# A change to a kernel

A Trainium2 kernel in raw Bass. Each change is traced through the code before it is run; then its result is given, and at the end why.

## The inputs

From the reference program:

~~~python
D_MODEL = 1024
BATCH = 1
SEQ = 256
DEPTH = 2
A_HEADS = 16
A_KV_HEADS = 4
A_HEAD_DIM = 64
A_REP = A_HEADS // A_KV_HEADS
IDX_HEADS = 8
IDX_DIM = 64
IDX_TOPK_MAX = 256
Q_BLOCK = 128
A_Q = A_HEADS * A_HEAD_DIM
A_KV = A_KV_HEADS * A_HEAD_DIM
A_IN = A_Q + 2 * A_KV + IDX_HEADS * IDX_DIM + IDX_DIM + IDX_HEADS
A_SPLITS = (A_Q, A_Q + A_KV, A_Q + 2 * A_KV, A_Q + 2 * A_KV + IDX_HEADS * IDX_DIM,
            A_Q + 2 * A_KV + IDX_HEADS * IDX_DIM + IDX_DIM)
B_HEADS = 4
B_DK = D_MODEL // 2 // B_HEADS
B_DV = D_MODEL // B_HEADS
B_GATE_RANK = 16
B_GATE_TAU = 16.0
B_CHUNK = 64
B_QK = B_HEADS * B_DK
B_V = B_HEADS * B_DV
B_IN = 2 * B_QK + 2 * B_V + B_GATE_RANK
B_SPLITS = (B_QK, 2 * B_QK, 2 * B_QK + B_V, 2 * B_QK + 2 * B_V)
D_FF = 4 * D_MODEL
ROPE_THETA = 500000.0
ROT_DIM = A_HEAD_DIM // 4
LN_EPS = 1e-5
RMS_EPS = 1e-6
DN_ALPHA = (2 * DEPTH) ** 0.25
DN_BETA = (8 * DEPTH) ** -0.25
N_A_LAYERS = (DEPTH + 1) // 2
N_B_LAYERS = DEPTH // 2
DEPTH_2 = 1
def setup_inputs(seed=0):
    out = dict(first_inputs(seed))
    for name, value in second_inputs(seed + 1).items():
        if name != "x":
            out[name + "_2"] = value
    return out
def setup_inputs(seed=0):
    import zlib
    import numpy as np
    out = dict(_drawn_inputs(seed))
    spreads = {}
    factors = {'b_b_a': 4.426,
     'b_g_norm': 8.0,
     'b_fgt_2': 32.856,
     'lam_q1_2': 4.431,
     'lam_k1_2': 3.186,
     'lam_k2_2': 2.822,
     'diff_norm_2': 2.768,
     'b_glu_2': 7.302,
     'conv_dw_b_2': 3.971,
     'conv_ln_g_2': 2.797,
     'conv_ln_b_2': 8.0,
     'b_gate_2': 8.0,
     'ffn_dw_b_2': 3.892}
    for name, (base, spread) in spreads.items():
        noise = np.random.default_rng([zlib.crc32(name.encode()), seed]).standard_normal(out[name].shape)
        drawn = base * np.exp(spread * noise) if base else spread * noise
        out[name] = __import__('jax').numpy.asarray(drawn.astype(out[name].dtype))
    for name, factor in factors.items():
        out[name] = (out[name] * factor).astype(out[name].dtype)
    return out
~~~

## The kernel

This version passes the check below. Parts that the changes do not touch are left out, as marked.

~~~python
import numpy as np
import concourse.bass as bass
from concourse import mybir
from concourse.alu_op_type import AluOpType as ALU
from contextlib import ExitStack
P = 128
S = 256
D = 1024
DB = D // P
RING = 4
UT = 16
UW = UT * P
AHEAD = 3
NEG = -1.0e30
TAKEN = -3.0e38
TOPK = min(256, S // 4)
ALPHA = 4 ** 0.25
CONV_K = 31
CPAD = CONV_K - 1
FB = 22
VECTORS = [("ln_mix_g", 16), ("ln_mix_b", 16), ("ln_mlp_g", 16), ("ln_mlp_b", 16), ("b_b_a", 4), ("b_g_norm", 2),
           ("norm_mix_pre_2", 8), ("norm_mix_post_2", 8), ("norm_x_pre_2", 8), ("norm_x_post_2", 8),
# ... lines 23 to 25 left out
COL = {}
for _name, _n in VECTORS:
    COL[_name] = sum(n for m, n in VECTORS[:len(COL)])
NV = sum(n for _, n in VECTORS)
UNITS = [("iq", 2), ("k", 1), ("v", 1), ("q", 4), ("ao", 4),
# ... lines 31 to 38 left out
COUNT = dict(UNITS)
U0 = {}
NU = 0
# ... lines 42 to 44 left out
GLA_FILL = {1: ("gr", 0), 3: ("gr", 1)}
def plan():
    job, last, n = {}, {}, [0]
    def add(name, i=0, unit=None, banks=1):
        job[name, i] = n[0]
        n[0] += banks
        if unit:
            last[U0[unit] + i] = n[0] - 1
    def units(name, count, banks=1):
        for i in range(count):
            add(name, i, name, banks)
    def norm(name, mean=False):
        if mean:
            add(name + "_mean")
        add(name + "_sq"); add(name + "_rstd")
# ... lines 60 to 64 left out
    for i in range(4):
        add("rope", 4 + i)
    units("ao", 4); norm("ln0", True)
    for layer in range(2):
        for half in range(2):
            units(f"up{layer}{half}", 8); units(f"dn{layer}{half}", 8)
        norm(f"ln{2 * layer + 1}", True)
        if layer == 0:
            units("gq", 2); units("gk", 2); add("alow"); add("gate_a", 0); add("gate_a", 1)
# ... lines 74 to 82 left out
            add("gla_sq"); add("gla_rstd", 0); add("gla_rstd", 1)
            units("go", 4); norm("ln2", True)
    norm("pre_mix")
    units("aq", 2); add("fg")
# ... lines 87 to 102 left out
JOB, LAST = plan()
CONSTS = [("ident", P), ("ones", S), ("causal", S), ("chunk", S), ("perm", P), ("level", 7 * 64), ("scan", S),
          ("inv", 1), ("rot", 1), ("norot", 1), ("ln_eps", 1), ("rms_eps", 1), ("one", 1), ("zero", 1)]
CC = {}
for _name, _n in CONSTS:
    CC[_name] = sum(n for m, n in CONSTS[:len(CC)])
NC = sum(n for _, n in CONSTS)
def shape_constants():
    c = np.zeros((P, NC), np.float32)
    def put(name, a):
        c[:, CC[name]:CC[name] + a.shape[1]] = a
    i = np.arange(P)
    put("ident", np.eye(P))
    put("ones", np.ones((P, S)))
    put("causal", np.concatenate([np.zeros((P, P)), np.where(i[None] <= i[:, None], 0.0, NEG)], 1))
# ... lines 118 to 141 left out
def build(nc, units_d, x_d, mem_d, pos_d, vec_d, const_d, narrow_a_d, narrow_b_d, narrow_f_d, w_a2_d, b_fgt_d, lam_d, out_d):
    f32, f32r = mybir.dt.float32, mybir.dt.float32r
    i32 = mybir.dt.int32
    ACT, AX = mybir.ActivationFunctionType, mybir.AxisListType
    ctx = ExitStack()
    with ctx:
        def sem(name):
            return ctx.enter_context(nc.semaphore(name))
        def sbuf(name, shape, dt=f32, where=ctx):
            return where.enter_context(nc.sbuf_tensor(name, shape, dt))
# ... lines 152 to 164 left out
        def const(name, a=0, b=None):
            n = dict(CONSTS)[name]
            return consts[:, CC[name] + a:CC[name] + (n if b is None else b)]
        def vcol(name, i=0):
            return vec[:, COL[name] + i:COL[name] + i + 1]
        ident, ones = const("ident"), const("ones", 0, P)
        lg = [sbuf(f"lg{i}", [P, 2, S]) for i in range(2)]
        pr = [sbuf(f"pr{i}", [P, 2, S]) for i in range(2)]
# ... lines 173 to 177 left out
        def stage(*tensors):
            with ExitStack() as own:
                return [sbuf(t[0], t[1], t[2] if len(t) > 2 else f32, own) for t in tensors]
# ... lines 181 to 213 left out
        lin = [ctx.enter_context(nc.psum_tensor(f"lin{i}", [P, 2, S], f32)) for i in range(RING)]
        att = [ctx.enter_context(nc.psum_tensor(f"att{i}", [P, 512], f32)) for i in range(4)]
# ... lines 216 to 228 left out
        pT_psum, pT_sb, pv_psum, o_done = sem("pT_psum"), sem("pT_sb"), sem("pv_psum"), sem("o_done")
# ... lines 230 to 240 left out
        ff_conv, ff_tanh, ff_y, ff_hi, ff_lo = sem("ff_conv"), sem("ff_tanh"), sem("ff_y"), sem("ff_hi"), sem("ff_lo")
        dve_step, act_step = sem("dve_step"), sem("act_step")
        def counts(events):
            n, out = 0, {}
            for name, k in events:
                out[name] = n
                n += k
            return out
        SPLIT = counts([(e, 4) for e in ("x", "ao", "mlp0", "gla", "go", "mlp1", "mix", "out", "mem", "xq")] + [("xo", 2), ("ffn", 4)])
        NORMED = counts([("ln0", 4), ("ln1", 4), ("ln2", 4), ("ln3", 4), ("post_mix", 4), ("post_x", 4), ("post_ffn", 4)])
        SCALED = counts([(e, 3) for e in ("ln0", "ln1", "ln2", "ln3", "pre_mix", "mem", "pre_x", "pre_ffn")])
        CENTERED = counts([(e, 3) for e in ("ln0", "ln1", "ln2", "ln3", "conv")])
        SQUARED = counts([("ln0", 4), ("ln1", 4), ("ln2", 4), ("ln3", 4), ("pre_mix", 4), ("conv", 2), ("mem", 4),
                          ("post_mix", 4), ("pre_x", 4), ("post_x", 4), ("pre_ffn", 4), ("post_ffn", 4)])
        INV = counts([(e, 1) for e in ("ln0", "ln1", "gla", "ln2", "ln3", "pre_mix", "ya", "conv", "mem", "post_mix", "pre_x",
                                       "post_x", "pre_ffn", "post_ffn")])
        SUMMED = {"ln0": 0, "ln1": 8, "ln2": 16, "ln3": 24}
        def per(n, g, step):
            return n if g is None else n + g * step
        def evacuated(eng, j, g=None):
            eng.wait_ge(evac[j % RING], per(j // RING + 1, g, 1))
        def filled(eng, j, g=None):
            eng.wait_ge(job_done, per(j + 1, g, RING))
        class Chain:
            def __init__(self, eng, s):
                self.eng, self.sem, self.n, self.g, self.step = eng, s, 0, None, 0
            def link(self, ins):
                ins.then_inc(self.sem, 1)
                self.n += 1
                self.eng.wait_ge(self.sem, per(self.n, self.g, self.step))
            def enter(self, g, step):
                self.g, self.step, self.first = g, step, self.n
            def leave(self, times):
                assert self.n - self.first == self.step, (self.n - self.first, self.step)
                self.n, self.g = self.first + times * self.step, None
        UNITS_ATT = [("A", i, None) for i in range(16)] + [("D", j, t) for j in range(4) for t in range(2)] \
            + [("F", i, None) for i in range(8)] + [("X", j, None) for j in range(4)]
        ATT0 = {k: [u[0] for u in UNITS_ATT].index(k) for k in "ADFX"}
        def att_keys(u, m):
            k, i, t = UNITS_ATT[u]
            return {"X": S, "D": P * ((t or 0) + 1)}.get(k, P * (m + 1))
        def att_blocks(u):
            return [(m, b) for m in range(1 if UNITS_ATT[u][0] == "D" else 2) for b in range(att_keys(u, m) // P)]
        def att_rows(u):
            k, i, t = UNITS_ATT[u]
            return slice(64 * (i % 2), 64 * (i % 2) + 64) if k in "AF" else slice(0, P)
        def att_cols(u):
            k, i, t = UNITS_ATT[u]
            return slice(P * t, P * t + P) if k == "D" else slice(0, S)
        def att_out(u):
            k, i, t = UNITS_ATT[u]
            return {"A": qT, "D": aqT, "F": fqT, "X": xqT}[k][att_rows(u), i // 2 if k in "AF" else i, att_cols(u)]
        def att_scores(u, m):
            bank, at = (m, 0) if UNITS_ATT[u][0] == "D" else (u % 2, S * m)
            return att[bank][:, at:at + att_keys(u, m)]
        def free_after(u, kinds):
            return u - 1 if u and UNITS_ATT[u][0] in kinds and UNITS_ATT[u - 1][0] in kinds else u
        block = ctx.enter_context(nc.Block())
        @block.sync
        def _(sp):
            def load(u, g=None):
                if u >= RING:
                    sp.wait_ge(lo_ready, per(u - RING + 1, g, RING))
                sp.dma_start(raw[u % RING][:], units_d[per(u, g, RING)]).then_inc(raw_full[u % RING], 16)
            load(0)
            sp.dma_start(h[:], x_d).then_inc(x_loaded, 16)
            for u in range(1, RING):
                load(u)
            with sp.Fori(0, NU // RING - 1) as g:
                for u in range(RING, 2 * RING):
                    load(u, g)
            for u in range(NU // RING * RING, NU):
                load(u)
            for c in range(4):
                sp.wait_ge(normed, NORMED["post_ffn"] + c + 1)
                sp.dma_start(out_d[:, 2 * c:2 * c + 2, :], h[:, 2 * c:2 * c + 2, :]).then_inc(out_stored, 16)
            sp.wait_ge(out_stored, 64)
        @block.gpsimd
        def _(pool):
            def low_part(u, g=None):
                pool.wait_ge(hi_ready, per(u + 1, g, RING))
                nc.gpsimd.tensor_tensor(wlo[u % RING][:], raw[u % RING][:], whi[u % RING][:].bitcast(f32), ALU.subtract).then_inc(lo_ready, 1)
            pool.wait_ge(lo_ready, 1)
            for u in range(1, RING):
                low_part(u)
            with pool.Fori(0, NU // RING - 1) as g:
                for u in range(RING, 2 * RING):
                    low_part(u, g)
            for u in range(NU // RING * RING, NU):
                low_part(u)
        @block.tensor
        def _(pe):
            mm = nc.tensor.matmul
            def bank(j, g=None):
                if j >= RING:
                    evacuated(pe, j - RING, g)
                return lin[j % RING]
            def three(out, w, a, first, last):
                mm(out, w[0], a[0], start=first, stop=False)
                mm(out, w[0], a[1], start=False, stop=False)
                return mm(out, w[1], a[0], start=False, stop=last)
            def tile(u, i, n=1):
                return (whi[u % RING][:, i * P:(i + n) * P], wlo[u % RING][:, i * P:(i + n) * P])
            def arrived(u, g=None):
                pe.wait_ge(lo_ready, per(u + 1, g, RING))
            def unit_up(u, j, g=None):
                arrived(u, g)
                o = bank(j, g)
                for m in range(2):
                    for k in range(DB):
                        last = three(o[:, m, :], tile(u, m * DB + k), (xh[:, k, :], xl[:, k, :]), k == 0, k == DB - 1)
                last.then_inc(job_done, 1)
            def unit_first(u, j, event):
                arrived(u)
                o = bank(j)
                for c in range(4):
                    have(event, c + 1)
                    for m in range(2):
                        for k in (2 * c, 2 * c + 1):
                            last = three(o[:, m, :], tile(u, m * DB + k), (xh[:, k, :], xl[:, k, :]), m == k == 0, m == 1 and k == DB - 1)
                last.then_inc(job_done, 1)
            def unit_down(u, j, first, g=None):
                arrived(u, g)
                o = bank(j, g)
                for k in range(UT):
                    if first is not None and k % 2 == 0:
                        pe.wait_ge(flo, first + k // 2 + 1)
                    last = three(o[:, 0, :], tile(u, k), (fh[:, k, :], fl[:, k, :]), k == 0, k == UT - 1)
                last.then_inc(job_done, 1)
            def unit_tok(u, j):
                arrived(u)
                o = bank(j)
                for t in range(2):
                    for k in range(DB):
                        at = slice(t * P, (t + 1) * P)
                        last = three(o[:, t, :], (xh[:, k, at], xl[:, k, at]), tile(u, 2 * k, 2), k == 0, k == DB - 1)
                last.then_inc(job_done, 1)
            def unit_wide(u, j, a):
                arrived(u)
                for b in range(2):
                    o = bank(j + b)
                    for m in range(2):
                        for k in range(4):
                            last = three(o[:, m, :], tile(u, (2 * b + m) * 4 + k), (a[0][:, k, :], a[1][:, k, :]), k == 0, k == 3)
                    last.then_inc(job_done, 1)
            def ups(name, event=None):
                for i in range(COUNT[name]):
                    if event and i == 0:
                        unit_first(U0[name], JOB[name, 0], event)
                    else:
                        unit_up(U0[name] + i, JOB[name, i])
            def have(event, n=4):
                pe.wait_ge(split_lo, SPLIT[event] + n)
            def keep_warm(n):
                for _ in range(n):
                    mm(att[3][:, 0:P], ident, ident, start=True, stop=True)
            def token_sum(o, col, block, first, last, width=P):
                flat = o[:].rearrange("p a s -> p (a s)")
                for t in range(2):
                    ins = mm(flat[:, (col + t) * width:(col + t + 1) * width], block[:, t * P:(t + 1) * P], ones[:, 0:width],
                             start=first and t == 0, stop=last and t == 1)
                return ins
            def square_sum(name, blocks=DB):
                o = bank(JOB[name + "_sq", 0])
                for m in range(blocks):
                    if m % 2 == 0:
                        pe.wait_ge(squared, SQUARED[name] + m // 2 + 1)
                    last = token_sum(o, 0, squares_of[m // 2][:, m % 2, :], m == 0, m == blocks - 1)
                last.then_inc(job_done, 1)
            def spread(name, i=0, heads=1):
                pe.wait_ge(inv_ready, INV[name] + 1)
                o = bank(JOB[name + "_rstd", i])
                for n in range(heads):
                    for t in range(2):
                        col = 2 * (i * heads + n) + t
                        last = mm(o[:, n, t * P:(t + 1) * P], inv[:, col:col + 1].broadcast_to([P, P]), ident, start=True, stop=True)
                last.then_inc(job_done, 1)
            def norm(name, idle=6):
                keep_warm(idle)
                square_sum(name)
                keep_warm(4)
                spread(name)
                keep_warm(11)
            def layer_norm(name):
                keep_warm(5)
                pe.wait_ge(z_summed, SUMMED[name] + DB)
                mm(bank(JOB[name + "_mean", 0])[:, 0, :], ones, zsum[:], start=True, stop=True).then_inc(job_done, 1)
                norm(name)
            def att_logits(u):
                k, i, t = UNITS_ATT[u]
                if free_after(u, "AFX"):
                    pe.wait_ge(neg_ready, free_after(u, "AFX"))
                for m in range(2):
                    o = att_scores(u, m)
                    w = att_keys(u, m)
                    q = slice((m if t is None else t) * P, (m if t is None else t) * P + P)
                    r = att_rows(u)
                    if k == "A":
                        pe.wait_ge(roped, 5 + i // 4)
                        keys = kT if i // 4 % 2 == i % 2 else kswap
                        last = mm(o, qT[r, i // 2, q], keys[r, i // 8, 0:w], start=True, stop=True)
                    elif k == "D":
                        r = slice(64 * m, 64 * m + 64)
                        last = mm(o, aqT[r, i, q], akT[r, i, 0:w], start=True, stop=True)
                    elif k == "F":
                        mm(o, fqT[r, i // 2, q], fkT[r, i // 2, 0:w], start=True, stop=False)
                        last = mm(o, ident[0:8, i:i + 1].broadcast_to([8, P]), fc[:, 0:w], start=False, stop=True)
                    else:
                        last = mm(o, xqT[:, i, q], xkT[:, i, :], start=True, stop=True)
                last.then_inc(lg_ready, 1)
            def att_transpose(u):
                pe.wait_ge(p_ready, u + 1)
                if u:
                    pe.wait_ge(pT_sb, u)
                for n, (m, b) in enumerate(att_blocks(u)):
                    last = nc.tensor.transpose(att[2][:, n * P:(n + 1) * P], pr[u % 2][:, m, b * P:(b + 1) * P], ident)
                last.then_inc(pT_psum, 1)
            def att_values(u):
                k, i, t = UNITS_ATT[u]
                pe.wait_ge(pT_sb, u + 1)
                if free_after(u, "AF"):
                    pe.wait_ge(o_done, free_after(u, "AF"))
                for n, (m, b) in enumerate(att_blocks(u)):
                    o = att[3][att_rows(u), m * P:(m + 1) * P]
                    if k == "A":
                        v = v_tok[:, b, 64 * (i // 4):64 * (i // 4) + 64]
                    elif k == "F":
                        v = fv_tok[:, b, 64 * i:64 * i + 64]
                    else:
                        v = (av_tok if k == "D" else xv_tok)[:, b, i * P:(i + 1) * P]
                    last = mm(o, v, pT[u % 2][:, n, :], start=b == 0, stop=b == att_keys(u, m) // P - 1)
                last.then_inc(pv_psum, 1)
            def att_step(s, u0, n):
                if s < n:
                    att_logits(u0 + s)
                if 2 <= s < n + 2:
                    att_transpose(u0 + s - 2)
                if 3 <= s < n + 3:
                    att_values(u0 + s - 3)
            ups("iq", "x")
            pe.wait_ge(consts_loaded, 16)
            pe.wait_ge(narrow_a_loaded, 16)
            o = bank(JOB["ik", 0])
            for k in range(DB):
                last = mm(o[:, 0, :], narrow_a[:, k, 0:P], h[:, k, :], start=k == 0, stop=k == DB - 1)
            last.then_inc(job_done, 1)
            o = bank(JOB["iw", 0])
            for t in range(2):
                for k in range(DB):
                    last = mm(o[:, t, 0:8], h[:, k, t * P:(t + 1) * P], narrow_a[:, k, P:P + 8], start=k == 0, stop=k == DB - 1)
            last.then_inc(job_done, 1)
            def rope(r, raw_jobs, src):
                for j in raw_jobs:
                    evacuated(pe, j)
                o = bank(JOB["rope", r])
                n = src.shape[1]
                mm(o[:, 0:n, :], const("perm"), src, start=True, stop=True).then_inc(job_done, 1)
            rope(0, [JOB["iq", 0]], iqT[:, 0:2, :])
            rope(1, [JOB["iq", 1]], iqT[:, 2:4, :])
            rope(2, [JOB["ik", 0]], ikT[:])
            ups("k")
            unit_tok(U0["v"], JOB["v", 0])
            rope(3, [JOB["k", 0]], kT[:])
            pe.wait_ge(roped, 3)
            for i in range(6):
                o = bank(JOB["idx", i])
                t, heads = (0, range(i, 8, 2)) if i < 2 else (1, [(0, 2), (4, 6), (1, 3), (5, 7)][i - 2])
                w = P * (t + 1)
                for n, hd in enumerate(heads):
                    r = slice(64 * (hd % 2), 64 * (hd % 2) + 64)
                    last = mm(o[:].rearrange("p a s -> p (a s)")[:, n * w:(n + 1) * w], iqT[r, hd // 2, t * P:(t + 1) * P], ikT[r, 0, 0:w], start=True, stop=True)
                last.then_inc(job_done, 1)
            ups("q")
            for i in range(4):
                rope(4 + i, [JOB["q", i]], qT[:, 2 * i:2 * i + 2, :])
            pe.wait_ge(kswapped, 2)
            evacuated(pe, JOB["v", 0])
            for s in range(16 + 3):
                att_step(s, ATT0["A"], 16)
            ups("ao", "ao")
            layer_norm("ln0")
            def mlp(layer):
                for half in range(2):
                    up, dn = f"up{layer}{half}", f"dn{layer}{half}"
                    if half == 0:
                        unit_first(U0[up], JOB[up, 0], f"mlp{layer}")
                        for i in range(1, 8):
                            unit_up(U0[up] + i, JOB[up, i])
                    else:
                        with pe.Fori(0, 2) as g:
                            for i in range(RING):
                                unit_up(U0[up] + i, JOB[up, i], g)
                    with pe.Fori(0, 2) as g:
                        for i in range(RING):
                            unit_down(U0[dn] + i, JOB[dn, i], None if i else 8 * (2 * layer + half), g)
                layer_norm(f"ln{2 * layer + 1}")
            mlp(0)
            ups("gq", "gla")
            ups("gk")
            pe.wait_ge(gla_loaded, 32)
            pe.wait_ge(normed, NORMED["ln1"] + 4)
            o = bank(JOB["alow", 0])
            for k in range(DB):
                last = mm(o[0:16, 0, :], narrow_b[:, k, :], h[:, k, :], start=k == 0, stop=k == DB - 1)
            last.then_inc(job_done, 1)
            evacuated(pe, JOB["alow", 0])
            for i in range(2):
                o = bank(JOB["gate_a", i])
                for n in range(2):
                    hd = 2 * i + n
                    last = mm(o[:, n, :], w_a2[:, hd * P:(hd + 1) * P], alow[:], start=True, stop=True)
                last.then_inc(job_done, 1)
            for i in range(4):
                unit_tok(U0["gv"] + i, JOB["gv", i])
            def level(l):
                if l < 6:
                    pe.wait_ge(lvl_qk, l + 1)
                o = bank(JOB["level", l])[:].rearrange("p a (b s) -> p (a b) s", s=64)
                for hd in range(4):
                    for c in range(4):
                        at = slice(c * 64, c * 64 + 64)
                        both = qk[:, 4 * (l % 2) + hd, at]
                        keys, queries = (both, both) if l < 6 else (gkT[:, hd, at], gqT[:, hd, at])
                        last = mm(o[64 * (c % 2):64 * (c % 2) + 64, hd * 2 + c // 2, :], keys, queries, start=True, stop=True)
                last.then_inc(job_done, 1)
            for l in range(7):
                if l in GLA_FILL:
                    name, i = GLA_FILL[l]
                    unit_up(U0[name] + i, JOB[name, i])
                level(l)
            unit_up(U0["gr"] + 2, JOB["gr", 2])
            pe.wait_ge(kd_ready, 1)
            for t in range(2):
                o = bank(JOB["kd", t])[:].rearrange("p a s -> p (a s)")
                for hd in range(4):
                    last = nc.tensor.transpose(o[:, hd * P:(hd + 1) * P], qk[:, hd, t * P:(t + 1) * P], ident)
                last.then_inc(job_done, 1)
            kd_tok = gtmp[:].rearrange("p (t a) s -> p t (a s)", t=2)
            keep_warm(5)
            pe.wait_ge(attn_acc, 7)
            pe.wait_ge(q_decayed, 1)
            for t in range(2):
                evacuated(pe, JOB["kd", t])
            for i in range(4):
                evacuated(pe, JOB["gv", i])
            for c in range(3):
                t, r = c // 2, slice(64 * (c % 2), 64 * (c % 2) + 64)
                for i in range(2):
                    o = bank(JOB["state", i]) if c == 0 else att[2 * c - 2 + i][:].rearrange("p (a s) -> p a s", s=S)
                    for n in range(2):
                        hd = 2 * i + n
                        last = mm(o[:, n, :], kd_tok[r, t, hd * P:(hd + 1) * P], gv_tok[r, t, hd * S:(hd + 1) * S], start=True, stop=True)
                    last.then_inc(state_psum if c else job_done, 1)
            for t in range(2):
                for i in range(2):
                    o = bank(JOB["gla_o", 2 * t + i])[:].rearrange("p a (b s) -> p (a b) s", s=P)
                    if t == 0:
                        evacuated(pe, JOB["state", i])
                    else:
                        pe.wait_ge(state_ready, 2 + i + 1)
                    for n in range(2):
                        hd = 2 * i + n
                        for dv in range(2):
                            at = slice(hd * S + dv * P, hd * S + dv * P + P)
                            mm(o[:, 2 * n + dv, :], gv_tok[:, t, at], attnD[:, hd * 2 + t, :], start=True, stop=False)
                            for c in (1,) if t == 0 else (2, 3):
                                last = mm(o[:, 2 * n + dv, 64 * (c % 2):64 * (c % 2) + 64], state[c - 1][:, hd, dv * P:(dv + 1) * P],
                                          gqT[:, hd, c * 64:c * 64 + 64], start=False, stop=c != 2)
                    last.then_inc(job_done, 1)
            unit_up(U0["gr"] + 3, JOB["gr", 3])
            o = bank(JOB["gla_sq", 0])
            for hd in range(4):
                pe.wait_ge(gla_squared, hd + 1)
                for b in range(2):
                    last = token_sum(o, 2 * hd, z[:, 2 * hd + b, :], hd == b == 0, hd == 3 and b == 1, 64)
            last.then_inc(job_done, 1)
            keep_warm(3)
            for i in range(2):
                spread("gla", i, 2)
            keep_warm(9)
            ups("go", "go")
            layer_norm("ln2")
            mlp(1)
            norm("pre_mix")
            ups("aq", "mix")
            pe.wait_ge(mix_loaded, 48)
            o = bank(JOB["fg", 0])
            for k in range(DB):
                last = mm(o[0:8, 0, :], narrow_f[:, k, :], z[:, k, :], start=k == 0, stop=k == DB - 1)
            last.then_inc(job_done, 1)
            ups("ak")
            for i in range(2):
                unit_tok(U0["av"] + i, JOB["av", i])
            for name in ("fq", "fk"):
                ups(name)
            for i in range(2):
                unit_tok(U0["fv"] + i, JOB["fv", i])
            fill = [("c", i) for i in range(4)] + [("s", i) for i in range(6)]
            for s, (name, i) in enumerate(fill):
                unit_up(U0[name] + i, JOB[name, i])
                if s == 0:
                    pe.wait_ge(fc_ready, 1)
                    for n in range(2):
                        for name in ("aq", "ak", "av", "fq", "fk", "fv"):
                            evacuated(pe, JOB[name, n])
                att_step(s, ATT0["D"], 16)
            unit_up(U0["gate0"], JOB["gate0", 0])
            att_step(10, ATT0["D"], 16)
            for i in range(1, 4):
                unit_up(U0["gate0"] + i, JOB["gate0", i])
                att_step(10 + i, ATT0["D"], 16)
                if i == 1:
                    pe.wait_ge(ya_squared, 2)
                    o = bank(JOB["ya_sq", 0])
                    for hd in range(4):
                        last = token_sum(o, 2 * hd, z[:, hd, :], hd == 0, hd == 3, 64)
                    last.then_inc(job_done, 1)
                elif i == 2:
                    spread("ya", 0, 2)
                    spread("ya", 1, 2)
            def branch(n, b, i):
                if i == 0:
                    pe.wait_ge(b_lo, 2 * n + 2)
                unit_wide(U0[f"br{b}"] + i, JOB[f"br{b}", i], (bhi, blo))
            for i in range(2):
                branch(0, 0, i)
                att_step(14 + i, ATT0["D"], 16)
            for i in range(4):
                unit_up(U0["gate3"] + i, JOB["gate3", i])
                att_step(16 + i, ATT0["D"], 16)
            for i in range(2):
                branch(1, 3, i)
            for i in range(4):
                unit_up(U0["gate1"] + i, JOB["gate1", i])
                if i == 1:
                    o = bank(JOB["conv_mean", 0])
                    pe.wait_ge(conv_done, 1)
                    for m in range(4):
                        last = mm(o[:, 0, :], ones, conv[:, m, :], start=m == 0, stop=m == 3)
                    last.then_inc(job_done, 1)
                elif i == 2:
                    square_sum("conv", 4)
                elif i == 3:
                    spread("conv")
            for i in range(2):
                branch(2, 1, i)
            ups("gate2")
            for i in range(2):
                branch(3, 2, i)
            for i in range(4):
                if i == 0:
                    unit_first(U0["out"], JOB["out", 0], "out")
                else:
                    unit_up(U0["out"] + i, JOB["out", i])
                if i == 1:
                    square_sum("mem")
                elif i == 2:
                    spread("mem")
            unit_first(U0["xk"], JOB["xk", 0], "mem")
            square_sum("post_mix")
            unit_up(U0["xk"] + 1, JOB["xk", 1])
            spread("post_mix")
            unit_tok(U0["xv"], JOB["xv", 0])
            square_sum("pre_x")
            unit_tok(U0["xv"] + 1, JOB["xv", 1])
            spread("pre_x")
            unit_first(U0["xq"], JOB["xq", 0], "xq")
            for i in range(2):
                for name in ("xk", "xv"):
                    evacuated(pe, JOB[name, i])
            evacuated(pe, JOB["xq", 0])
            att_step(0, ATT0["X"], 4)
            unit_up(U0["xq"] + 1, JOB["xq", 1])
            evacuated(pe, JOB["xq", 1])
            for s in range(1, 4 + 3):
                att_step(s, ATT0["X"], 4)
            arrived(U0["xo"])
            banks = [bank(JOB["xo", 0] + b) for b in range(2)]
            for c in range(2):
                have("xo", c + 1)
                for b in range(2):
                    for m in range(2):
                        for k in (2 * c, 2 * c + 1):
                            last = three(banks[b][:, m, :], tile(U0["xo"], (2 * b + m) * 4 + k), (xh[:, k, :], xl[:, k, :]), m == k == 0, m == 1 and k == 3)
                    if c:
                        last.then_inc(job_done, 1)
            unit_wide(U0["xo"] + 1, JOB["xo", 1], (xh, xl))
            norm("post_x", 0)
            norm("pre_ffn")
            ups("fu", "ffn")
            for n in range(DB * FB):
                i, k = divmod(n, FB)
                if n % UT == 0:
                    arrived(U0["fd"] + n // UT)
                if k == 0:
                    o = bank(JOB["fd", i])
                if i == 0:
                    pe.wait_ge(ff_lo, k + 1)
                last = three(o[:, 0, :], tile(U0["fd"] + n // UT, n % UT), (gh[:, k, :], gl[:, k, :]), k == 0, k == FB - 1)
                if k == FB - 1:
                    last.then_inc(job_done, 1)
            norm("post_ffn", 0)
        @block.scalar
        def _(act):
            f = nc.scalar.activation
            chain = Chain(act, act_step)
            eps_ln, eps_rms, one = const("ln_eps"), const("rms_eps"), const("one")
            def two(t, c):
                return t[:, 2 * c:2 * c + 2, :]
            def high_part(u, g=None, used=None):
                if u >= NU:
                    return
                act.wait_ge(raw_full[u % RING], per(16 * (u // RING + 1), g, 16))
                if u >= RING:
                    act.wait_ge(job_done, per(LAST[u - RING] + 1 if used is None else used, g, RING))
                f(whi[u % RING][:], raw[u % RING][:], ACT.Copy).then_inc(hi_ready, 1)
            def unit(name, i):
                high_part(U0[name] + i + AHEAD)
                filled(act, JOB[name, i])
            def passed(name):
                for i in range(COUNT[name]):
                    high_part(U0[name] + i + AHEAD)
            def copy(name, i, dst, scale=1.0):
                unit(name, i)
                j = JOB[name, i]
                f(dst, lin[j % RING][:], ACT.Copy, scale=scale).then_inc(evac[j % RING], 1)
            def split(event, src, ready, n=4):
                for c in range(n):
                    ready(c)
                    f(two(xh, c), two(src, c), ACT.Copy).then_inc(split_hi, 1)
            def squares(name, src, ready, n=4, bias=None):
                for c in range(n):
                    ready(c)
                    if bias is None:
                        last = f(squares_of[c][:], two(src, c), ACT.Square)
                    else:
                        for m in range(2):
                            last = f(squares_of[c][:, m, :], src[:, 2 * c + m, :], ACT.Square, bias=bias(2 * c + m))
                    last.then_inc(squared, 1)
            def deviation(name, over, eps, n=2):
                width = P if n == 2 else 64
                j = JOB[name + "_sq", 0]
                filled(act, j)
                if INV[name]:
                    act.wait_ge(inv_ready, INV[name])
                sums = lin[j % RING][:].rearrange("p a s -> p (a s)")[:, 0:n * width].rearrange("p (n w) -> p n w", w=width)[:, :, 0]
                f(dev[:, 0:n], sums, ACT.Sqrt, scale=1.0 / over, bias=eps).then_inc(evac[j % RING], 1)
            def is_scaled(name):
                return lambda c: act.wait_ge(scaled, SCALED[name] + c + 1) if c < 3 else evacuated(act, JOB[name + "_rstd", 0])
            def is_normed(name):
                return lambda c: act.wait_ge(normed, NORMED[name] + c + 1)
            def is_centered(name, n=4):
                return lambda c: act.wait_ge(centered, CENTERED[name] + c + 1) if c < n - 1 else evacuated(act, JOB[name + "_mean", 0])
            def layer_norm(name, event, bias):
                squares(name, z, is_centered(name))
                deviation(name, D, eps_ln)
                if event:
                    for c in range(4):
                        is_scaled(name)(c)
                        for m in (2 * c, 2 * c + 1):
                            last = f(xh[:, m, :], z[:, m, :], ACT.Identity, bias=bias(m))
                        last.then_inc(split_hi, 1)
            def att_exp(u):
                act.wait_ge(neg_ready, u + 1)
                if u >= 2:
                    act.wait_ge(pT_psum, u - 1)
                for m in range(2):
                    w = att_keys(u, m)
                    last = f(pr[u % 2][:, m, 0:w], lg[u % 2][:, m, 0:w], ACT.Exp, scale=-1.0, bias=nmax[:, u % 2, m:m + 1],
                             accum_out=rsum[:, u % 2, m:m + 1])
                last.then_inc(exp_done, 1)
            def att_transposed(u):
                act.wait_ge(pT_psum, u + 1)
                if u >= 2:
                    act.wait_ge(pv_psum, u - 1)
                n = len(att_blocks(u))
                f(pT[u % 2][:, 0:n, :], att[2][:, 0:n * P].rearrange("p (n q) -> p n q", q=P), ACT.Copy).then_inc(pT_sb, 1)
            def att_result(u):
                act.wait_ge(pv_psum, u + 1)
                n = 1 if UNITS_ATT[u][0] == "D" else 2
                f(att_out(u), att[3][att_rows(u), 0:n * P], ACT.Copy).then_inc(o_done, 1)
            def att_step(s, u0, n):
                if 2 <= s < n + 2:
                    att_transposed(u0 + s - 2)
                if s < n:
                    att_exp(u0 + s)
                if 3 <= s < n + 3:
                    att_result(u0 + s - 3)
            act.wait_ge(dve_step, 1)
            chain.link(f(dev[:], zsum[:, 0:8], ACT.Copy))
            high_part(0)
            act.dma_start(posi[:], pos_d.partition_broadcast(P)).then_inc(pos_loaded, 16)
            act.dma_start(consts[:], const_d).then_inc(consts_loaded, 16)
            split("x", h, lambda c: act.wait_ge(x_loaded, 16))
            act.dma_start(narrow_a[:], narrow_a_d).then_inc(narrow_a_loaded, 16)
            act.dma_start(vec[:], vec_d).then_inc(vec_loaded, 16)
            for u in range(1, AHEAD):
                high_part(u)
            act.wait_ge(reduced, 2)
            f(sinT[:], sinT[:], ACT.Sin).then_inc(trig, 1)
            f(cosT[:], cosT[:], ACT.Sin).then_inc(trig, 1)
            for i in range(2):
                copy("iq", i, two(iqT, i))
            j = JOB["ik", 0]
            filled(act, j)
            f(ikT[:, 0, :], lin[j % RING][:, 0, :], ACT.Copy).then_inc(evac[j % RING], 1)
            copy("k", 0, kT[:])
            copy("v", 0, v_tok[:])
            for i in range(6):
                j = JOB["idx", i]
                filled(act, j)
                if i >= 2:
                    act.wait_ge(idx_acc, i - 1)
                f(rbuf[i % 2][:], lin[j % RING][:].rearrange("p a s -> p (a s)"), ACT.Relu, scale=64 ** -0.5).then_inc(evac[j % RING], 1)
            for i in range(4):
                copy("q", i, two(qT, i))
            for s in range(16 + 3):
                att_step(s, ATT0["A"], 16)
            split("ao", qT, lambda c: act.wait_ge(o_done, 4 * c + 4))
            passed("ao")
            layer_norm("ln0", "mlp0", lambda m: vcol("ln_mix_b", m))
            def mlp(layer):
                for half in range(2):
                    up, dn = f"up{layer}{half}", f"dn{layer}{half}"
                    base = 8 * (2 * layer + half)
                    with act.Fori(0, 2) as g:
                        for i in range(RING):
                            j = JOB[up, i]
                            high_part(U0[up] + i + AHEAD, g, j)
                            filled(act, j, g)
                            f(relu[i % 2][:], lin[j % RING][:], ACT.Relu).then_inc(evac[j % RING], 1)
                            act.wait_ge(sqr_done, per(base + i + 1, g, RING))
                            f(fh[:, bass.ds(g * 8 + 2 * i, 2), :], sqr[i % 2][:], ACT.Copy).then_inc(fhi, 1)
                    with act.Fori(0, 2) as g:
                        for i in range(RING):
                            high_part(U0[dn] + i + AHEAD, g, JOB[dn, i])
                layer_norm(f"ln{2 * layer + 1}", "gla" if layer == 0 else None, lambda m: vcol("ln_mlp_b", m))
# ... lines 878 to 892 left out
            def gla_fill(name, i):
                unit(name, i)
                f(two(rgate, i), lin[JOB[name, i] % RING][:], ACT.Tanh, scale=0.5).then_inc(gr_tanh, 1)
            def level_decay(l):
                act.wait_ge(lvl_arg, l + 1)
                f(decay[:], gtmp[:], ACT.Exp, scale=1.0 / 16).then_inc(lvl_exp, 1)
# ... lines 899 to 957 left out
            def branch_split(n, src, ready):
                for c in range(2):
                    ready(c)
                    f(two(bhi, c), two(src, c), ACT.Copy).then_inc(b_hi, 1)
            def gates(b, i):
                unit(f"gate{b}", i)
                j = JOB[f"gate{b}", i]
                for m in range(2):
                    col = b * 8 + 2 * i + m
                    last = f(gate[:, 2 * i + m, :], lin[j % RING][:, m, :], ACT.Tanh, scale=0.5, bias=hvec[:, col:col + 1])
                last.then_inc(evac[j % RING], 1)
# ... lines 969 to 1093 left out
        def _(dve):
# ... lines 1095 to 1097 left out
            def two(t, c):
                return t[:, 2 * c:2 * c + 2, :]
            def over(row, n=2):
                return row[:, None, :].broadcast_to([P, n, S])
            def psum(j, g=None):
                filled(dve, j, g)
                return lin[j % RING]
            def read_out(ins, j):
                ins.then_inc(evac[j % RING], 1)
            def low(event, src, c):
                dve.wait_ge(split_hi, SPLIT[event] + c + 1)
                v.tensor_tensor(two(xl, c), two(src, c), two(xh, c).bitcast(f32), ALU.subtract).then_inc(split_lo, 1)
            def inverse(name, n=2):
                evacuated(dve, JOB[name + "_sq", 0])
                v.reciprocal(inv[:, 0:n], dev[:, 0:n]).then_inc(inv_ready, 1)
            def center(name, t, width, n=4):
                j = JOB[name + "_mean", 0]
                p = psum(j)
                for c in range(n):
                    ins = v.scalar_tensor_tensor(out=two(t, c), in0=over(p[:, 0, :]), scalar=-1.0 / width, in1=two(t, c), op0=ALU.mult, op1=ALU.add)
                    if c < n - 1:
                        ins.then_inc(centered, 1)
                    else:
                        read_out(ins, j)
            def is_centered(name, n=4):
                dve.wait_ge(centered, CENTERED[name] + n - 1)
                evacuated(dve, JOB[name + "_mean", 0])
            def scale(name, c, src, dst, g_name, i=0):
                j = JOB[name + "_rstd", 0]
                p = psum(j)
                for m in (2 * c, 2 * c + 1):
                    ins = v.scalar_tensor_tensor(out=dst[:, m, :], in0=src[:, m, :], scalar=vcol(g_name, i + m), in1=p[:, 0, :], op0=ALU.mult, op1=ALU.mult)
                if c < 3:
                    ins.then_inc(scaled, 1)
                else:
                    read_out(ins, j)
            def layer_norm(name, layer, event, g_name, b_name):
                def bias(m):
                    return vcol(b_name, DB * layer + m)
                def low_biased(c):
                    dve.wait_ge(split_hi, SPLIT[event] + c + 1)
                    for m in (2 * c, 2 * c + 1):
                        ins = v.scalar_tensor_tensor(out=xl[:, m, :], in0=z[:, m, :], scalar=bias(m), in1=xh[:, m, :].bitcast(f32), op0=ALU.add, op1=ALU.subtract)
                    ins.then_inc(split_lo, 1)
                center(name, z, D)
                link(v.memset(zsum[:], 0.0))
                inverse(name)
                is_centered(name)
                for c in range(4):
                    scale(name, c, z, z, g_name, DB * layer)
                    if event and c:
                        low_biased(c - 1)
                if event:
                    low_biased(3)
                dve.wait_ge(scaled, SCALED[name] + 3)
                evacuated(dve, JOB[name + "_rstd", 0])
                for m in range(DB):
                    ins = v.tensor_scalar(h[:, m, :], z[:, m, :], bias(m), None, ALU.add)
                    if m % 2:
                        ins.then_inc(normed, 1)
                dve.wait_ge(normed, NORMED[name] + 4)
            def rms(name, src, dst, g_name, event):
                inverse(name)
                for c in range(4):
                    scale(name, c, src, dst, g_name)
                    if c:
                        low(event, dst, c - 1)
                low(event, dst, 3)
# ... lines 1166 to 1179 left out
            def add_up(m, n, g=None):
                v.tensor_tensor(zsum[:, None, :], zsum[:, None, :], z[:, m, :] if g is not None else z[:, m:m + 1, :], ALU.add).then_inc(z_summed, 1)
                dve.wait_ge(z_summed, per(n, g, RING))
            def residual(name, norm):
                for i in range(4):
                    j = JOB[name, i]
                    read_out(v.scalar_tensor_tensor(out=two(z, i), in0=two(h, i), scalar=ALPHA, in1=psum(j)[:], op0=ALU.mult, op1=ALU.add), j)
                    evacuated(dve, j)
                    for m in (2 * i, 2 * i + 1):
                        add_up(m, SUMMED[norm] + m + 1)
# ... lines 1190 to 1219 left out
            def att_step(s, u0, n):
                if s < n:
                    att_neg(u0 + s)
                if 1 <= s < n + 1:
                    att_scale(u0 + s - 1)
# ... lines 1225 to 1233 left out
            TURN, MAGIC = 2 * np.pi, 12582912.0
# ... lines 1235 to 1248 left out
            def rope(r, dst):
                j = JOB["rope", r]
                n = dst.shape[1]
                p = psum(j)
                read_out(v.tensor_tensor(rtmp[:, 0:n, :], p[:, 0:n, :], over(sinT, n), ALU.mult), j)
                link(v.tensor_tensor(dst, dst, over(cosT, n), ALU.mult))
                evacuated(dve, j)
                v.tensor_tensor(dst, dst, rtmp[:, 0:n, :], ALU.add).then_inc(roped, 1)
                dve.wait_ge(roped, r + 1)
# ... lines 1258 to 1293 left out
            def mlp(layer):
                for half in range(2):
                    up, dn = f"up{layer}{half}", f"dn{layer}{half}"
                    base = 8 * (2 * layer + half)
                    with dve.Fori(0, 2) as g:
                        for i in range(RING):
                            evacuated(dve, JOB[up, i], g)
                            v.tensor_tensor(sqr[i % 2][:], relu[i % 2][:], relu[i % 2][:], ALU.mult).then_inc(sqr_done, 1)
                            dve.wait_ge(fhi, per(base + i + 1, g, RING))
                            at = bass.ds(g * 8 + 2 * i, 2)
                            v.tensor_tensor(fl[:, at, :], sqr[i % 2][:], fh[:, at, :].bitcast(f32), ALU.subtract).then_inc(flo, 1)
                    with dve.Fori(0, 2) as g:
                        for i in range(RING):
                            j = JOB[dn, i]
                            p = psum(j, g)
                            m = bass.ds(g * 4 + i, 1)
                            if half == 0:
                                ins = v.scalar_tensor_tensor(out=z[:, m, :], in0=h[:, m, :], scalar=ALPHA, in1=p[:, 0:1, :], op0=ALU.mult, op1=ALU.add)
                            else:
                                ins = v.tensor_tensor(z[:, m, :], z[:, m, :], p[:, 0:1, :], ALU.add)
                            read_out(ins, j)
                            if half:
                                evacuated(dve, j, g)
                                add_up(m, SUMMED[f"ln{2 * layer + 1}"] + i + 1, g)
                layer_norm(f"ln{2 * layer + 1}", layer, "gla" if layer == 0 else None, "ln_mlp_g", "ln_mlp_b")
# ... lines 1319 to 1336 left out
            def level_args(l):
                half = 32 >> l
                if l:
                    dve.wait_ge(lvl_exp, l)
                b, out = [x.rearrange("p (n two w) -> p n two w", two=2, w=half) for x in (flat_b, flat_t)]
                r = b[:, :, 0, half - 1:half].broadcast_to([P, 4 * S // (2 * half), half])
                v.tensor_tensor(out[:, :, 0, :], r, b[:, :, 0, :], ALU.subtract)
                v.tensor_tensor(out[:, :, 1, :], b[:, :, 1, :], r, ALU.subtract).then_inc(lvl_arg, 1)
            def level_pairs(l):
                half = 32 >> l
                dve.wait_ge(lvl_exp, l + 1)
                if l >= 2:
                    filled(dve, JOB["level", l - 2])
                for side, src in ((0, gkT), (1, gqT)):
                    part = [t.rearrange("p a (n two w) -> p (a n) two w", two=2, w=half)[:, :, side, :] for t in (qk[:, 4 * (l % 2):4 * (l % 2) + 4, :], src[:], decay[:])]
                    ins = v.tensor_tensor(part[0], part[1], part[2], ALU.mult)
                ins.then_inc(lvl_qk, 1)
# ... lines 1354 to 1369 left out
            def gr_silu(i):
                j = JOB["gr", i]
                dve.wait_ge(gr_tanh, i + 1)
                read_out(v.scalar_tensor_tensor(out=two(rgate, i), in0=two(rgate, i), scalar=1.0, in1=lin[j % RING][:], op0=ALU.add, op1=ALU.mult), j)
# ... lines 1374 to 1400 left out
            for c in (1, 2):
                for i in range(2):
# ... lines 1403 to 1405 left out
                    for n in range(2):
                        hd = 2 * i + n
                        ins = v.scalar_tensor_tensor(out=state[c][:, hd, :], in0=state[c - 1][:, hd, :], scalar=decay[:, hd, c * 64 + 63:c * 64 + 64],
                                                     in1=att[2 * c - 2 + i][:, n * S:(n + 1) * S], op0=ALU.mult, op1=ALU.add)
                    ins.then_inc(state_ready, 1)
            def gated(hd):
                evacuated(dve, JOB["gla_o", hd // 2])
                evacuated(dve, JOB["gla_o", 2 + hd // 2])
                for dv in range(2):
                    m = 2 * hd + dv
                    ins = v.scalar_tensor_tensor(out=rgate[:, m, :], in0=rgate[:, m, :], scalar=vcol("b_g_norm", dv), in1=qk[:, m, :], op0=ALU.mult, op1=ALU.mult)
                link(ins)
# ... lines 1418 to 1478 left out
            def branch_low(n, src):
                for c in range(2):
                    dve.wait_ge(b_hi, 2 * n + c + 1)
                    v.tensor_tensor(two(blo, c), two(src, c), two(bhi, c).bitcast(f32), ALU.subtract).then_inc(b_lo, 1)
# ... lines 1483 to 1496 left out
            TAPS = 8
# ... lines 1498 to 1616 left out
def tiles_up(w, blocks):
    out = []
    for pair in blocks:
        cols = np.concatenate([np.arange(c, c + P) for c in pair])
        kb = w.shape[0] // P
        out.append(w[:, cols].reshape(kb, P, len(pair), P).transpose(1, 2, 0, 3).reshape(P, -1))
    return out
def pairs(start, n, step=P):
    return [(start + 2 * i * step, start + (2 * i + 1) * step) for i in range(n // 2)]
def tiles_tok(w, start, n):
    return [w[:, start + i * S:start + (i + 1) * S].reshape(DB, P, S).transpose(1, 0, 2).reshape(P, -1) for i in range(n)]
def tiles_wide(w):
    return tiles_up(w, [tuple(range(i * 512, i * 512 + 512, P)) for i in range(2)])
def tiles_down(w):
    return tiles_up(w, [(i * P,) for i in range(8)])
# ... lines 1632 to 1659 left out
def by_partition(w):
    return np.ascontiguousarray(w.reshape(-1, P, w.shape[1]).transpose(1, 0, 2))
def kernel(**inputs):
# ... lines 1663 to 1682 left out
    args = [nc.dram_tensor(n + "_dram", v.shape, mybir.dt.from_np(v.dtype), kind="ExternalInput").ap() for n, v in arrays.items()]
    out = nc.dram_tensor("out_dram", (P, DB, S), mybir.dt.float32, kind="ExternalOutput").ap()
# ... lines 1685 to 1689 left out
~~~

## The check

Each version is built for the chip and then run in the instruction-level simulator with its race detector on. The run must end, and the outputs must be finite and agree with the reference within bounds. A version can fail by a data race, a semaphore race, a deadlock, NaN or inf, wrong values, a read of memory that it has not written, or a refusal by the build. The simulator fills memory that was never written with NaN and refuses most reads of bytes that still belong to an earlier tile.

## Change 1, to the kernel above

~~~diff
--- before.py
+++ after.py
@@ -393,7 +393,7 @@
                 pe.wait_ge(split_lo, SPLIT[event] + n)
             def keep_warm(n):
                 for _ in range(n):
-                    mm(att[3][:, 0:P], ident, ident, start=True, stop=True)
+                    mm(att[0][:, 0:P], ident, ident, start=True, stop=True)
             def token_sum(o, col, block, first, last, width=P):
                 flat = o[:].rearrange("p a s -> p (a s)")
                 for t in range(2):
@@ -517,6 +517,7 @@
             evacuated(pe, JOB["v", 0])
             for s in range(16 + 3):
                 att_step(s, ATT0["A"], 16)
+            keep_warm(9)
             ups("ao", "ao")
             layer_norm("ln0")
             def mlp(layer):
@@ -696,6 +697,7 @@
                     square_sum("mem")
                 elif i == 2:
                     spread("mem")
+            keep_warm(10)
             unit_first(U0["xk"], JOB["xk", 0], "mem")
             square_sum("post_mix")
             unit_up(U0["xk"] + 1, JOB["xk", 1])
@@ -704,6 +706,7 @@
             square_sum("pre_x")
             unit_tok(U0["xv"] + 1, JOB["xv", 1])
             spread("pre_x")
+            keep_warm(12)
             unit_first(U0["xq"], JOB["xq", 0], "xq")
             for i in range(2):
                 for name in ("xk", "xv"):
@@ -714,6 +717,7 @@
             evacuated(pe, JOB["xq", 1])
             for s in range(1, 4 + 3):
                 att_step(s, ATT0["X"], 4)
+            keep_warm(8)
             arrived(U0["xo"])
             banks = [bank(JOB["xo", 0] + b) for b in range(2)]
             for c in range(2):
~~~

### Trace

1. The hunks in order:
- `keep_warm` changes its target from `att[3][:, 0:P]` to `att[0][:, 0:P]`: 128 fp32 columns of another PSUM bank, at every call.
- `keep_warm(9)` is added after the A attention loop.
- `keep_warm(10)` is added before `unit_first(U0["xk"], ...)`.
- `keep_warm(12)` is added before `unit_first(U0["xq"], ...)`.
- `keep_warm(8)` is added after the X loop.
- No semaphore, wait or job index changes.

2. Legality. `att` tensors are `[P, 512]` fp32, so each is 2 KiB per partition, one bank. The output 0:128 fits, and `ident` remains the operand for both sides. `pe.wait_ge(consts_loaded, 16)` stands before the first `keep_warm`, so `ident` is loaded. Closed.

3. Printed users of `att[0]`. `att_scores` gives bank `u % 2` for A, F and X, and bank `m` for D. The GLA state uses `att[2 * c - 2 + i]`, so c=1, i=0 is `att[0]` and c=2 uses `att[2]` and `att[3]`. The scores are consumed by `att_neg`, partly left out. Its release is visible in `pe.wait_ge(neg_ready, free_after(u, "AFX"))`.

4. First added call. Could DVE still be reading scores of unit 14 (bank 0) when the nine matmuls write? PE's last step, s=18, runs `att_values(15)`, which waits `pT_sb >= 16`. ACT makes that increment in `att_transposed(15)` at s=17. ACT ran `att_exp(15)` at s=15 with `act.wait_ge(neg_ready, 16)`. Thus `pT_sb` 16 follows `neg_ready` 16, past the reads of units 14 and 15. The score reads are ordered before the warm writes. ACT may still be in `att_result(15)` reading `att[3]`, but the new target is a different bank. Closed by the `pT_sb` wait.

5. The older calls in `layer_norm("ln0")` and `mlp(0)` come after this point with no new `att[0]` scores. In GLA, `keep_warm(5)` precedes the state matmuls. PE then writes `att[0]` for c=1 with `start=True`, in order on the same engine, and a fresh start overwrites the warm values. No partial sum is open there.

6. Does `keep_warm(3)` after `gla_sq` overwrite state that DVE has not read? DVE's loop `for c in (1, 2)`, `for i in range(2)` increments `state_ready` four times: `att[0]`, `att[1]`, `att[2]`, `att[3]`. PE waits `state_ready >= 2 + i + 1`, that is 3 and then 4, in the t=1 `gla_o` pass. Both come before `keep_warm(3)`, and value 3 already covers the `att[0]` reader. Between the c=1 write and that wait there is no `keep_warm`. Closed.

7. `norm("pre_mix")` issues its warm matmuls before the first D logits. For u=16, `free_after` returns 16, so `neg_ready >= 16` is required, and the D scores start afresh. During D and F, steps 0 to 19, the PE code calls `token_sum`, `spread` and `square_sum` directly, and none of them calls `keep_warm`. No warm write falls between F's pair `start=True, stop=False` and `start=False`.

8. `keep_warm(10)`. F's last unit is 31, with unit 30 in bank 0. `att_values(31)` ran at s=18 with `pT_sb >= 32`. ACT had passed `neg_ready >= 32` in `att_exp(31)` earlier in its stream. The reads are finished. The `ups`, `branch` and memory work uses `lin` only.

9. `keep_warm(12)`. X starts at unit 32, bank 0. Its logits come after the warm matmuls on PE, and `free_after(32, "AFX")` gives 31. Could the warm values corrupt them? Both m halves use `start=True` on columns 0:256 and 256:512, single matmuls without accumulation. The Trainium skill's PSUM page says `first_mm` clears the bits over the bank but not the data, so the m=1 start does not spoil half 0. Matmuls complete in program order by the TensorE page. Closed.

10. `keep_warm(8)`. Units 34 (bank 0) and 35 (bank 1) are last. `att_values(35)` waits `pT_sb >= 36`, and ACT's `att_exp(35)` waited `neg_ready >= 36` before that increment. DVE no longer reads `att[0]`. ACT's `att_result(35)` can still read `att[3]`, and on the old target these eight writes would have met it; on `att[0]` they do not. The following `lin` banks are acquired by `bank`, unchanged.

11. Deadlock: `keep_warm` neither waits nor increments, so counts such as `job_done` and `pv_psum` stay as they were. The additions only delay PE.

12. Unseen lines of DVE and ACT might touch `att[0]` otherwise; the printed PE program gives them only scores and state to read. The riskiest access is `keep_warm(8)` right after X, closed by `pT_sb >= 36` following `neg_ready >= 36`; next is `keep_warm(3)`, closed by `state_ready` 3 and 4. The printed lines show no fault, so the forecast is a pass.

Verdict before the run: it passes the check (chance of passing: 92 in 100).

### Result

The version passed the check.

## Why change 1 passed

A near version failed with a data race:

~~~text
PsumBankConflict: PSUM bank conflict (core 0): Activation READ(att3) and the earlier PE WRITE(att3) both use PSUM bank 7, partitions 0-31, and nothing orders them: the earlier instruction is PE instruction #568 and engine Activation is only synchronized with PE instructions through #557.
Prior Instruction I-880 :  PE Matmult out=[dt.float32@att3_set:[[512, 128], [1, 128]]] in=[dt.float32@consts_set:[[1735, 128], [1, 128]], dt.float32@consts_set:[[1735, 128], [1, 128]]] start_tensor_calc=True stop_tensor_calc=True tile_size=(128, 128) tile_position=(0, 0) 
[cut]
~~~

From that version to this one:

~~~diff
--- before.py
+++ after.py
@@ -394,5 +394,5 @@
             def keep_warm(n):
                 for _ in range(n):
-                    mm(att[3][:, 0:P], ident, ident, start=True, stop=True)
+                    mm(att[0][:, 0:P], ident, ident, start=True, stop=True)
             def token_sum(o, col, block, first, last, width=P):
                 flat = o[:].rearrange("p a s -> p (a s)")
~~~

The easiest place to break is the new `keep_warm(9)` straight after A attention. PE has issued the last values, but ACT may still be copying results from `att[3]`. `att_values` waits only `o_done >= free_after(u, "AF")`, which is 14 for unit 15, so even `att_result(14)` may be pending. That is safe for the values because units 14 and 15 use rows 0-63 and 64-127, but a warm matmul covers all 128 partitions.

The line that keeps it right is `mm(att[0][:, 0:P], ident, ident, ...)`. Its scores were released earlier: `att_values(15)` waits `pT_sb >= 16`, and ACT reaches that increment only after `att_exp(15)` waited `neg_ready >= 16`.

The near version differs only in writing `att[3]`. Its message names that tensor, an ACT read and PE #568, bank 7, partitions 0-31. The read is likely `att_result(14)`, since unit 15's rows exclude partitions 0-31.

Before the change, the first `keep_warm` came after `ups("ao", "ao")`, whose split waited for `o_done` up to 16. The deciding rule is in the message and the skill's PSUM page: two engines must be ordered on one bank and quadrant.

On a chip. No chip run of this version is shown, and a pass in the simulator leaves that open.

The trace in hindsight. The forecast was right. Step 4 decided it, closing the score readers of `att[0]` and noting that ACT may still read `att[3]`. It names only `att_result(15)`; unit 14's read is also unordered there, and better fits the message's partitions.

Step 7 is false in a detail: "During D and F, steps 0 to 19, the PE code calls `token_sum`, `spread` and `square_sum` directly". `square_sum("conv", 4)` comes in the `gate1` loop, after step 19; only the other two fall inside. No `keep_warm` enters either way.

Steps 3, 4 and 7 to 10 rest on `neg_ready` marking the end of the score reads. Step 3 calls `att_neg` "partly left out", but its whole body is left out; only its call is printed. The pass settles that doubt in the simulator. The same overlap at `keep_warm(8)` on `att[3]` stands in the near version too, but the message shown does not report it.

To carry over. When full-width dummy matmuls are added right after an attention loop, check every pending reader of the target PSUM bank in all four quadrants, because a wait that suffices for half-width outputs may not cover a 128-partition write.
